# A change to a kernel

A Trainium2 kernel in Tile for eight cores. Each change is traced through the code before it is run; then its result is given, and at the end why.

## The inputs

From the reference program:

~~~python
D_MODEL = 1024
BATCH = 1
SEQ = 256
DEPTH = 2
N_HEADS = 8
KV_HEADS = 2
GROUP = N_HEADS // KV_HEADS
HEAD_DIM = 64
Q_DIM = N_HEADS * HEAD_DIM
KV_DIM = KV_HEADS * HEAD_DIM
WINDOW = 128
BLOCK = 128
NUM_BUCKETS = 32
MAX_DISTANCE = 128
CONV_DIM = 512
CONV_WIDTH = 31
N_BRANCHES = 2
GATE_DIM = N_BRANCHES * D_MODEL
IN_DIM = Q_DIM + 2 * KV_DIM + 2 * CONV_DIM + GATE_DIM
D_FF = 2816
PLE_DIM = 256
NEG_INF = -1e9
kernel_name = "hybrid_gated_swa_conformer_encoder"
_drawn_inputs = setup_float32
def setup_float32(seed: int = 0) -> dict:
    key = jax.random.key(0)
    ks = jax.random.split(key, 26)
    f32 = jnp.float32
    def w(k, shape, fan_in):
        return jax.random.normal(k, shape, f32) * (fan_in ** -0.5)
    def gain(k, shape):
        return 1.0 + 0.02 * jax.random.normal(k, shape, f32)
    L, D = DEPTH, D_MODEL
    return {
        "x": jax.random.normal(ks[0], (BATCH, SEQ, D), f32),
        "p": jax.random.normal(ks[1], (DEPTH, BATCH, SEQ, PLE_DIM), f32),
        "rel_bias": 0.1 * jax.random.normal(ks[2], (NUM_BUCKETS, N_HEADS), f32),
        "norm_ffn1": gain(ks[3], (L, D)),
        "w_ffn1_in": w(ks[4], (L, D, 2 * D_FF), D),
        "w_ffn1_out": w(ks[5], (L, D_FF, D), D_FF),
        "norm_mix": gain(ks[6], (L, D)),
        "w_in": w(ks[7], (L, D, IN_DIM), D),
        "q_norm": gain(ks[8], (L, HEAD_DIM)),
        "k_norm": gain(ks[9], (L, HEAD_DIM)),
        "sink": 0.5 * jax.random.normal(ks[10], (L, N_HEADS), f32),
        "conv_w": w(ks[11], (L, CONV_WIDTH, CONV_DIM), CONV_WIDTH),
        "conv_b": 0.02 * jax.random.normal(ks[12], (L, CONV_DIM), f32),
        "conv_ln_g": gain(ks[13], (L, CONV_DIM)),
        "conv_ln_b": 0.02 * jax.random.normal(ks[14], (L, CONV_DIM), f32),
        "w_attn_out": w(ks[15], (L, Q_DIM, D), Q_DIM),
        "w_conv_out": w(ks[16], (L, CONV_DIM, D), CONV_DIM),
        "w_o": w(ks[17], (L, D, D), D),
        "norm_ffn2": gain(ks[18], (L, D)),
        "w_ffn2_in": w(ks[19], (L, D, 2 * D_FF), D),
        "w_ffn2_out": w(ks[20], (L, D_FF, D), D_FF),
        "norm_pe": gain(ks[21], (L, D)),
        "w_pe_gate": w(ks[22], (L, D, D), D),
        "w_pe_proj": w(ks[23], (L, PLE_DIM, D), PLE_DIM),
    }
def setup_float32(seed=0):
    import zlib
    import numpy as np
    out = dict(_drawn_inputs(seed))
    spreads = {}
    factors = {'rel_bias': 8.0,
     'norm_ffn1': 5.686,
     'norm_mix': 6.101,
     'q_norm': 8.0,
     'k_norm': 8.0,
     'sink': 8.0,
     'conv_b': 14.215,
     'conv_ln_g': 18.909,
     'conv_ln_b': 24.563,
     'norm_ffn2': 6.232,
     'norm_pe': 64.0}
    for name, (base, spread) in spreads.items():
        noise = np.random.default_rng([zlib.crc32(name.encode()), seed]).standard_normal(out[name].shape)
        drawn = base * np.exp(spread * noise) if base else spread * noise
        out[name] = __import__('jax').numpy.asarray(drawn.astype(out[name].dtype))
    for name, factor in factors.items():
        out[name] = (out[name] * factor).astype(out[name].dtype)
    return out
def setup_inputs():
    return {k: jnp.asarray(v).astype(jnp.bfloat16) for k, v in setup_float32(0).items()}
~~~

## The kernel

This version passes the check below. Parts that the changes do not touch are left out, as marked.

~~~python
# ... lines 1 to 4 stand in the diff
BF = mybir.dt.bfloat16
H16 = mybir.dt.float16
ACTF = mybir.ActivationFunctionType
OP = mybir.AluOpType
AX = mybir.AxisListType
G = [list(range(8))]
AXES = ("core_a", "core_b", "hbm")
NEG = -1.0e9
L = 2
D = 1024
FF = 352
# ... lines 16 to 23 stand in the diff
    return {
        "w_ffn1_out": (None, AXES, None),
        "w_ffn2_out": (None, AXES, None),
        "conv_w": (None, None, AXES),
        "conv_b": (None, AXES),
# ... lines 29 to 31 left out
def bucket_ranges():
# ... lines 33 to 39 left out
    for b, lo, hi in large:
        res.append((b, -hi, -lo))
        res.append((16 + b, lo, hi))
    return res
def kernel(tc, ins, outs):
    nc = tc.nc
    out = outs[0]
    with (
        tc.sbuf_pool(name="const", bufs=1) as cp,
        tc.sbuf_pool(name="wts", bufs=1) as wp,
        tc.sbuf_pool(name="acts", bufs=1) as ap_,
        tc.sbuf_pool(name="tmp", bufs=2) as tp,
# ... lines 52 to 58 stand in the diff
        def big(name):
            return pp.tile([128, 512], F32, name=name, tag="big", bufs=3)
        def wide(name, dt=F32, w=512):
            return pp.tile([128, w], dt, name=name, tag="fo", bufs=2)
        def small(name, w=256):
# ... lines 64 to 72 stand in the diff
        grow = cp.tile([80, 128], BF, name="grow")
        gsrc = [ins[n].rearrange("l (k p) -> (l k) p", p=128)
                for n in ("norm_ffn1", "norm_mix", "norm_ffn2", "norm_pe", "conv_ln_g", "conv_ln_b")]
        goff = [0, 16, 32, 48, 64, 72, 80]
        def ld_g(i, eng):
            load(grow[goff[i]:goff[i + 1], :], gsrc[i], eng)
        ld_g(0, nc.sync)
# ... lines 80 to 168 stand in the diff
        nc.vector.memset(bd[0:64, 0:64], 1.0 / 64.0)
# ... lines 170 to 179 stand in the diff
        nc.vector.tensor_copy(i2[:], ident[:])
        nc.vector.tensor_copy(i2[0:64, 64:128], ident[0:64, 0:64])
        nc.vector.tensor_copy(i2[64:128, 0:64], ident[64:128, 64:128])
        xT = [ap_.tile([128, 8, 8, C], H16, name=f"xT_{h}") for h in range(NH)]
        tps, sqs, rs0 = [], [], []
        for h in range(NH):
            t = wide(f"tps{h}", BF, 1024)
            for k in range(8):
                nc.tensor.transpose(t[:, k * 128:(k + 1) * 128], xt[:, h, k * 128:(k + 1) * 128], ident[:])
            tps.append(t)
            if h == 0:
                gps0 = tpt("gps0", 96, BF)
                nc.tensor.transpose(gps0[:, 0:16], grow[0:16, :], ident[0:16, 0:16])
                g0 = cp.tile([128, 16], F32, name="g0")
                nc.vector.tensor_scalar_mul(g0[:], gps0[:, 0:16], C2 / 8.0)
            v = t[:].rearrange("p (k r c) -> p k r c", k=8, c=C)
            for q in range(2):
                nc.vector.tensor_tensor(
                    xT[h][:, :, 4 * q:4 * q + 4, :].rearrange("p r k c -> p k r c"), v[:, 4 * q:4 * q + 4],
                    g0[:, 4 * q:4 * q + 4].unsqueeze(2).unsqueeze(3).to_broadcast([128, 4, 8, C]), OP.mult)
            sq = tp.tile([128, 8, 128], BF, name="sq0")
            nc.scalar.activation(sq[:], t[:].rearrange("p (k t) -> p k t", k=8), ACTF.Square)
            sqs.append(sq)
        def x_stats_mm(h):
# ... lines 204 to 213 stand in the diff
            nc.vector.tensor_copy(rbf[:], rb[:])
            for b, lo, hi in bucket_ranges():
                n = hi - lo + 1
                nc.vector.tensor_copy(strip[0:1, lo + 255:hi + 256], rbf[:, b:b + 1].to_broadcast([1, n]))
            sdr = dp.tile([1, 512], BF, name="sdr")
            load(sdr[:], strip[0:1, :], nc.gpsimd)
            toep = cp.tile([128, 384], BF, name="toep")
            base = sdr[:]
# ... lines 222 to 239 stand in the diff
            inc = cc.remote_dma_broadcast_einops(dst, src, remote_sem=sem, **kw)
            cc.wait_inc(sem, inc, acquire=[dst_tile[:]])
        class Ffn:
            def __init__(self, l, which, h, u, rs):
                self.wi, self.wo = W[f"f{which}i", l], W[f"f{which}o", l]
                self.u, self.rs, self.ps, self.gu, self.b = u, rs, {}, {}, {}
                self.hid = tp.tile([128, 3, T], H16, name="hid")
            def mm(self, m, parts=(0, 1), ks=range(8)):
                rows = 128 if m < 2 else 96
                if m not in self.ps:
                    self.ps[m] = big("gu")
                for s in parts:
                    for k in ks:
                        nc.tensor.matmul(self.ps[m][0:rows, s * T:(s + 1) * T],
                                         self.wi[:, k, s * FF + m * 128:s * FF + m * 128 + rows],
                                         self.u[:, :, k, :], start=(k == 0 and s == 0), stop=(k == 7 and s == 1))
            def scale(self, m):
                rows = 128 if m < 2 else 96
                gu = tp.tile([128, 2, T], H16, name="gu")
                nc.vector.tensor_tensor(
                    gu[0:rows].rearrange("p s (r c) -> p s r c", c=C),
                    self.ps[m][0:rows, 0:2 * T].rearrange("p (s r c) -> p s r c", s=2, c=C),
                    self.rs[0:rows].unsqueeze(1).to_broadcast([rows, 2, 8, C]), OP.mult)
                th = tp.tile([128, T], H16, name="th")
                nc.scalar.activation(th[0:rows], gu[0:rows, 0, :], ACTF.Tanh, scale=0.5)
                b = tp.tile([128, T], H16, name="fb")
                nc.vector.scalar_tensor_tensor(b[0:rows], gu[0:rows, 0, :], 1.0 / 16.0, gu[0:rows, 1, :], OP.mult, OP.mult)
                self.gu[m], self.b[m] = th, b
            def hidden(self, m):
                rows = 128 if m < 2 else 96
                nc.vector.scalar_tensor_tensor(self.hid[0:rows, m, :], self.gu[m][0:rows], 1.0, self.b[m][0:rows],
                                               OP.add, OP.mult)
            def out(self, m):
                rows = 128 if m < 2 else 96
                if m == 0:
                    self.po = [wide("fo") for _ in range(2)]
                for d in range(8):
                    nc.tensor.matmul(self.po[d // 4][:, (d % 4) * T:(d % 4 + 1) * T],
                                     self.wo[0:rows, m, d * 128:(d + 1) * 128], self.hid[0:rows, m, :],
                                     start=(m == 0 and d % 4 == 0), stop=(m == 2 and d % 4 == 3))
            def send(self, cc, sem, recv):
                snd = tp.tile([128, 8, 8, C], H16, name="snd", bufs=2)
                for q in range(2):
# ... lines 283 to 292 stand in the diff
            r = new_res(h)
            nc.vector.scalar_tensor_tensor(r[:], ps, scale, res[h][:], OP.mult, OP.add)
            res[h] = r
        def reduce_mm(h, recv):
            ps = small("red")
            for s in range(8):
                nc.tensor.matmul(ps[:, 0:T], ident[:], recv[:, s, :], start=(s == 0), stop=(s == 7))
            return ps[:, 0:T].rearrange("p (k c) -> p k c", c=C)
        def scaled(h, g):
            hg = tp.tile([128, 8, C], H16, name="hg")
            nc.vector.tensor_tensor(hg[:], res[h][:], g.unsqueeze(2).to_broadcast([128, 8, C]), OP.mult)
            return hg
        def send_u(cc, hg, u, sem):
            xchg(cc, u, u[:].rearrange("p r k c -> p r (k c)"), hg[:].rearrange("p k c -> p (k c)"), sem, "ag")
        def squares(h):
            sq = tp.tile([128, 8, C], BF, name="sq")
            nc.scalar.activation(sq[:], res[h][:], ACTF.Square)
            return sq
        def stat_mm(sql):
            ps = small("ms")
            for i, sq in enumerate(sql):
                for k in range(8):
                    nc.tensor.matmul(ps[:, i * C:(i + 1) * C], ones_d[:], sq[:, k, :], start=(k == 0), stop=(k == 7))
            return ps
# ... lines 317 to 324 stand in the diff
            return ap.rearrange("p (h r c) -> p h r c", h=NH, c=C)
        def sview(snd, slot):
            return snd[:, :, slot, :].rearrange("p r (h c) -> p h r c", h=NH)
        class Mix:
            def __init__(self, l, u, s2):
                self.l, self.u, self.s2 = l, u, s2
                self.win = W["win", l]
                self.qk, self.vg, self.gp = big("qk"), big("vg"), big("gp")
                self.spec = dict(qk=(self.qk, 0, 0, 128), gat=(self.vg, 256, 256, 64), vv=(self.vg, 0, 128, 128),
                                 g0=(self.gp, 0, 320, 128), g1=(self.gp, 256, 448, 128))
                self.rsj = tp.tile([128, 256], F32, name="rsj", bufs=1)
                self.msb = tp.tile([128, 256], BF, name="msb", bufs=1)
                self.snd = tp.tile([128, 8, 4, 32], H16, name="msnd", bufs=1)
            def proj(self, which, h):
                ps, o, lo, n = self.spec[which]
                for k in range(8):
                    nc.tensor.matmul(ps[0:n, o + h * T:o + (h + 1) * T], self.win[:, k, lo:lo + n], self.u[h][:, :, k, :],
                                     start=(k == 0), stop=(k == 7))
# ... lines 343 to 345 left out
            def finish(self, cc, sem, recv):
                l, snd, rsj, proj = self.l, self.snd, self.rsj, self.proj
                qk, vv, gat = self.qk[:, 0:256], self.vg[:, 0:256], self.vg[:, 256:512]
                proj("qk", 1)
                sq = tp.tile([128, 256], BF, name="qsq", bufs=1)
# ... lines 351 to 353 left out
                ms = small("qms")
                nc.tensor.matmul(ms[:], epsm[:], self.msb[:], start=True, stop=False)
                nc.tensor.matmul(ms[:], bd[:], sq[:], start=False, stop=True)
                lg = tp.tile([128, 256], F32, name="lg", bufs=1)
                nc.scalar.activation(lg[:], ms[:], ACTF.Ln)
                rs = tp.tile([128, 256], F32, name="qrs", bufs=1)
# ... lines 360 to 399 left out
                for j in range(2):
                    mx = tp.tile([128, 3], F32, name="mx")
# ... lines 402 to 418 left out
                for j in range(2):
                    mx = mxs[j]
                    nc.vector.reciprocal(mx[:, 2:3], mx[:, 1:2])
                    pn = tp.tile([128, 256], H16, name="pn")
                    nc.vector.tensor_scalar_mul(pn[:], pes[j][:, 0:256], mx[:, 2:3])
                    conv(range(8 * j, 8 * j + 8))
                    tps = tpt("ptp", 256)
                    for kj in range(2):
                        nc.tensor.transpose(tps[:, kj * 128:(kj + 1) * 128], pn[:, kj * 128:(kj + 1) * 128], ident16[:])
                    nc.vector.tensor_copy(pT_[:, :, j * 128:(j + 1) * 128], tps[:].rearrange("p (a b) -> p a b", a=2))
                nc.scalar.activation(sview(snd, 1), hview(cv[:]), ACTF.Identity, bias=cT[:, 32 + l:33 + l])
                ops = small("ops")
# ... lines 431 to 439 stand in the diff
            om = tp.tile([128, 4, 32], H16, name="om", bufs=1)
            nc.vector.tensor_copy(om[0:64], rv[0:64, 0:8:2, 0, :])
            nc.vector.tensor_copy(om[64:128], rv[64:128, 1:8:2, 0, :])
            st = small("cst")
            for s in range(8):
                nc.tensor.matmul(st[:, 0:32], ones_d[:], rv[:, s, 1, :], start=(s == 0), stop=(s == 7))
            for s in range(8):
                nc.tensor.matmul(st[:, 32:64], ones_d[:], sq[:, s, :], start=(s == 0), stop=(s == 7))
            ya = small("ya")
            for d in range(8):
                for k in range(4):
                    nc.tensor.matmul(ya[:, d * 32:(d + 1) * 32], W["wao", l][:, k, d * 128:(d + 1) * 128], om[:, k, :],
                                     start=(k == 0), stop=(k == 3))
            mean = tp.tile([128, 32], F32, name="mean", bufs=1)
            nc.vector.tensor_copy(mean[:], st[:, 0:32])
            m2 = tp.tile([128, 32], F32, name="m2", bufs=1)
            nc.vector.tensor_tensor(m2[:], mean[:], mean[:], OP.mult)
            s2e = tp.tile([128, 32], F32, name="s2e", bufs=1)
            nc.vector.tensor_scalar(s2e[:], st[:, 32:64], 16.0, 1e-5, OP.mult, OP.add)
            var = tp.tile([128, 32], F32, name="var", bufs=1)
            nc.vector.tensor_tensor(var[:], s2e[:], m2[:], OP.subtract)
            rs = tp.tile([128, 32], F32, name="crs", bufs=1)
            dd = tp.tile([128, 4, 32], F32, name="dd", bufs=1)
            dg = tp.tile([128, 4, 32], F32, name="dg", bufs=1)
            for e in range(2):
# ... lines 465 to 471 stand in the diff
            zb = tp.tile([128, 4, 32], F32, name="zb", bufs=1)
# ... lines 473 to 482 stand in the diff
            def wo_mm(x, ks, first, last):
                for k in ks:
                    for d in range(8):
                        nc.tensor.matmul(ps[:, d * 32:(d + 1) * 32], W["wo", l][:, k, d * 128:(d + 1) * 128], x[:, k, :],
                                         start=(first and k == 0 and d == 0), stop=(last and k == 7 and d == 7))
            wo_mm(m1, range(8), True, False)
            yc = small("yc")
            m2c = tp.tile([128, 8, 32], H16, name="m2c", bufs=1)
# ... lines 491 to 493 left out
                        nc.tensor.matmul(yc[:, d * 32:(d + 1) * 32], W["wco", l][:, k, d * 128:(d + 1) * 128], cs[:, k, :],
                                         start=(k == 0), stop=(k == 3))
# ... lines 496 to 502 left out
        def pe_proj(l):
            ps = small("prj")
            for d in range(8):
                for k in range(2):
                    nc.tensor.matmul(ps[:, d * 32:(d + 1) * 32], W["wpp", l][:, k, d * 128:(d + 1) * 128], pT[:, l, k, :],
                                     start=(k == 0), stop=(k == 1))
# ... lines 509 to 511 left out
        def pe_mm(l, hg):
            ps = small("zps")
            for d in range(8):
                for k in range(8):
                    nc.tensor.matmul(ps[:, d * C:(d + 1) * C], W["wpg", l][:, k, d * 128:(d + 1) * 128], hg[:, k, :],
                                     start=(k == 0), stop=(k == 7))
            return ps
        def pe_end(l, h, ps, st, prj, out_):
            z = tp.tile([128, 8, C], F32, name="pz")
            nc.vector.tensor_tensor(z[:], ps[:, 0:T].rearrange("p (k c) -> p k c", c=C),
                                    st[:, 0, :].unsqueeze(1).to_broadcast([128, 8, C]), OP.mult)
            sg = tp.tile([128, 8, C], F32, name="pe_s")
            nc.scalar.activation(sg[:], z[:], ACTF.Tanh, scale=0.5)
            q = tp.tile([128, 8, C], F32, name="pq")
# ... lines 526 to 533 stand in the diff
                return [ap_.tile(shape, dt, name=f"{nm}_{l}{h}", tag=f"{nm}_{h}") for h in range(NH)]
            r1 = bufs("r1", [128, 8, 8 * C])
            u2 = bufs("u2", [128, 8, 8, C])
            s2 = bufs("s2", [128, 8, 2, C], F32)
            rm = ap_.tile([128, 8, 4, 32], H16, name=f"rm_{l}", tag="rm")
            u3 = bufs("u3", [128, 8, 8, C])
            s3 = ap_.tile([128, 8, 1, 2 * C], F32, name=f"s3_{l}", tag="s3")
            r2 = bufs("r2", [128, 8, 8 * C])
            u4 = None if last else bufs("u4", [128, 8, 8, C])
            s4 = bufs("s4", [128, 8, 1, C], F32)
            sems = {}
            def sem(t):
                return sems[id(t)]
            def block(tiles):
                return tc.collective(replica_groups=G, shared_outs=[t[:] for t in tiles], sems=len(tiles))
            def opened(cc, tiles):
                sems.update(zip((id(t) for t in tiles), cc.sems))
# ... lines 551 to 587 stand in the diff
                        nc.tensor.transpose(xps[:, k * 32:(k + 1) * 32], xo[:, k * 128:(k + 1) * 128], ident[0:32, 0:32])
                    for h in range(NH):
# ... lines 590 to 599 stand in the diff
                    gps = tpt("gps", 96, BF)
                    nc.tensor.transpose(gps[:, 0:80], grow[:], ident[0:80, 0:80])
                    gT = cp.tile([128, 80], F32, name="gT")
                    nc.vector.tensor_scalar_mul(gT[:, 0:48], gps[:, 0:48], C2 / 8.0)
                    nc.vector.tensor_scalar_mul(gT[:, 48:64], gps[:, 48:64], C2 / 64.0)
                    nc.vector.tensor_scalar_mul(gT[:, 64:72], gps[:, 64:72], C2)
# ... lines 606 to 642 stand in the diff
                            o = (2 * ll + k) * 32
                            nc.tensor.transpose(pps[:, o:o + 32], po[:, ll, k * 128:(k + 1) * 128], ident[0:32, 0:32])
                    pT = cp.tile([128, L, 2, 32], BF, name="pT")
                    nc.vector.tensor_copy(pT[:].rearrange("p l k c -> p (l k c)"), pps[:])
                mx = Mix(l, u2, s2)
                mx.proj("qk", 0)
# ... lines 649 to 683 stand in the diff
                opened(cc, r2 + ([] if last else u4 + s4))
                fa = Ffn(l, 2, 0, u3[0], s3[:, :, 0, 0:C])
                for m in range(3):
                    fa.mm(m)
                    fa.scale(m)
# ... lines 689 to 719 stand in the diff
                        pe_end(l, h, ps, st, prj, o)
                        fps = wide("fps", BF, 1024)
                        p0, p1 = 32 * h, 32 * h + C
                        for k in range(8):
                            nc.tensor.transpose(fps[p0:p1, k * 128:(k + 1) * 128], o[:, k, :], ident[:])
                        fs = tp.tile([128, D], BF, name="fsn")
                        nc.scalar.copy(fs[p0:p1, 0:512], fps[p0:p1, 0:512])
                        nc.vector.tensor_copy(fs[p0:p1, 512:1024], fps[p0:p1, 512:1024])
# ... lines 728 to 753 stand in the diff
~~~

## The check

Each version is built for the chip and then run in the instruction-level simulator with its race detector on. The run must end, and the outputs must be finite and agree with the reference within bounds. A version can fail by a data race, a semaphore race, a deadlock, NaN or inf, wrong values, a read of memory that it has not written, or a refusal by the build. The simulator fills memory that was never written with NaN and refuses most reads of bytes that still belong to an earlier tile. Tile gives a tile its slot at its first write; tiles of one tag take their slots in the order in which the code first writes them, while other ready work may be reordered; a deadlock over slots is found when the kernel is built. The race detector takes semaphore waits and drains, with what follows from them, as order. Queue order serves between TensorE's matmuls and transposes, except in the row-tile case below; on another engine it does not order a compute instruction's write after an earlier compute instruction's read, whatever the distance. It also counts as data races, when nothing orders them, two engines on one PSUM bank and 32-partition quadrant, reads included; two matmuls from different row tiles of one tiling mode into one bank and quadrant; and two Pool instructions in which different Q7 cores both read or both write the same 16 partitions, the cores being counted from each operand's start partition. A wait on an engine's compute instruction covers its earlier compute instructions. Most reads of SBUF or PSUM bytes last written under another tensor's name are refused, padding included.

## Change 1, to the kernel above

~~~diff
--- before.py
+++ after.py
@@ -1,4 +1,3 @@
-import math
 from concourse import bass, mybir
 from concourse.masks import make_identity
 F32 = mybir.dt.float32
@@ -16,8 +15,6 @@
 NH = 2
 T = 256 // NH
 C = T // 8
-DEPTH_Q = 3
-FREE_Q = 11
 C2, K1, K0 = 0.37550057, -3.33447552, 4.99758791
 MAGIC = 0x5F375A86
 def input_shard_spec():
@@ -52,7 +49,7 @@
         tc.psum_pool(name="ps", bufs=2) as pp,
         tc.tile_pool(name="dr", bufs=1, space=bass.MemoryType.DRAM) as dp,
         tc.manual_schedule(engines={mybir.EngineType.PE, mybir.EngineType.Activation, mybir.EngineType.DVE,
-                                    mybir.EngineType.SP}),
+                                    mybir.EngineType.SP, mybir.EngineType.Pool}),
     ):
         def load(dst, src, eng=None):
             return (eng or nc.sync).dma_start(out=dst, in_=src)
@@ -64,9 +61,13 @@
             return pp.tile([128, w], F32, name=name, tag="sm", bufs=2)
         def tpt(name, w, dt=H16):
             return pp.tile([128, w], dt, name=name, tag="tp", bufs=1)
-        nc.scalar.preload_act_table_set("natural_log_exp_and_others")
+        nc.scalar.preload_act_table_set("exp_and_others")
         ident = cp.tile([128, 128], BF, name="ident")
         make_identity(nc, ident[:])
+        flip = cp.tile([128, 128], BF, name="flip")
+        nc.gpsimd.memset(flip[:], 0.0)
+        nc.gpsimd.affine_select(out=flip[:], in_=flip[:], compare_op=OP.not_equal, fill=1.0, base=-127,
+                                pattern=[[1, 128]], channel_multiplier=1)
         xt = cp.tile([128, 2, D], BF, name="xt")
         for j in range(2):
             load(xt[:, j, :], ins["x"][0, j * 128:(j + 1) * 128, :])
@@ -80,89 +81,83 @@
         pid = nc.sync.partition_id()
         kv = pid // 4
         W = {}
-        chain = []
-        def wload(dst, src):
-            d = load(dst, src)
-            if len(chain) >= FREE_Q:
-                tc.add_manual_dep(
-                    d.ins, chain[-DEPTH_Q].ins.name,
-                    mybir.DependencyInfo(mybir.DependencyClass.Sync, mybir.DependencyReason.DATA),
-                    reason="bounded load queue")
-            chain.append(d)
+        PIECES = {}
+        def gated(name, l, lo, hi, gate):
+            for i, (dst, src) in enumerate(PIECES[name, l][lo:hi]):
+                d = load(dst, src)
+                if i == 0 and gate is not None:
+                    tc.add_manual_dep(
+                        d.ins, gate.ins.name,
+                        mybir.DependencyInfo(mybir.DependencyClass.Sync, mybir.DependencyReason.DATA),
+                        reason="weights queue behind the exchange")
         def w_cols(name, key, layer, pieces, width, nk=8):
             t = wp.tile([128, 8, width], BF, name=f"{name}{layer}", tag=name, bufs=1)
             src = ins[key][layer]
+            lst = []
             for k in range(0, 8, nk):
                 o = 0
                 for start, w in pieces:
-                    wload(t[:, k:k + nk, o:o + w],
-                          src[k * 128:(k + nk) * 128, bass.ds(start, w)].rearrange("(k p) f -> p k f", p=128))
+                    lst.append((t[:, k:k + nk, o:o + w],
+                                src[k * 128:(k + nk) * 128, bass.ds(start, w)].rearrange("(k p) f -> p k f", p=128)))
                     o += w
-            W[name, layer] = t
-        def w_rows(name, key, layer, kt, nk=1):
+            W[name, layer], PIECES[name, layer] = t, lst
+        def w_rows(name, key, layer, kt, nk=2):
             t = wp.tile([128, kt, D], BF, name=f"{name}{layer}", tag=name, bufs=1)
             src = ins[key][layer]
             full = src.shape[0] // 128
+            lst = []
             for k in range(0, full, nk):
                 n = min(nk, full - k)
-                wload(t[:, k:k + n, :], src[k * 128:(k + n) * 128, :].rearrange("(k p) f -> p k f", p=128))
+                lst.append((t[:, k:k + n, :], src[k * 128:(k + n) * 128, :].rearrange("(k p) f -> p k f", p=128)))
             if full < kt:
                 rem = src.shape[0] - full * 128
-                wload(t[0:rem, full, :], src[full * 128:, :])
-            W[name, layer] = t
-        def ld_f1i(l):
-            w_cols("f1i", "w_ffn1_in", l, [(pid * FF, FF), (pid * FF + 2816, FF)], 2 * FF, 2)
-        def ld_f1o(l):
-            w_rows("f1o", "w_ffn1_out", l, 3)
-        def ld_win(l):
-            w_cols("win", "w_in", l, [(pid * 64, 64), (kv * 64 + 512, 64), (pid * 64 + 768, 64),
-                                      (kv * 64 + 640, 64), (pid * 64 + 1280, 64), (pid * 256 + 1792, 256)], 576)
-        def ld_mixout(l):
-            w_rows("wao", "w_attn_out", l, 4)
-            w_rows("wco", "w_conv_out", l, 4)
-            w_rows("wo", "w_o", l, 8)
-        def ld_f2(l):
-            w_cols("f2i", "w_ffn2_in", l, [(pid * FF, FF), (pid * FF + 2816, FF)], 2 * FF, 4)
-            w_rows("f2o", "w_ffn2_out", l, 3)
-        def ld_pe(l):
-            w_rows("wpp", "w_pe_proj", l, 2)
-            w_rows("wpg", "w_pe_gate", l, 8)
-        ld_f1i(0)
+                lst.append((t[0:rem, full, :], src[full * 128:, :]))
+            W[name, layer], PIECES[name, layer] = t, lst
+        def declare(name, l):
+            if name in ("f1i", "f2i"):
+                w_cols(name, f"w_ffn{name[1]}_in", l, [(pid * FF, FF), (pid * FF + 2816, FF)], 2 * FF,
+                       2 if (name, l) == ("f1i", 0) else 4)
+            elif name == "win":
+                w_cols("win", "w_in", l, [(pid * 64, 64), (kv * 64 + 512, 64), (pid * 64 + 768, 64),
+                                          (kv * 64 + 640, 64), (pid * 64 + 1280, 64), (pid * 256 + 1792, 256)], 576)
+            else:
+                key, kt = dict(f1o=("w_ffn1_out", 3), f2o=("w_ffn2_out", 3), wao=("w_attn_out", 4), wco=("w_conv_out", 4),
+                               wo=("w_o", 8), wpp=("w_pe_proj", 2), wpg=("w_pe_gate", 8))[name]
+                w_rows(name, key, l, kt)
+        def fetch(name, l, gate=None, lo=0, hi=99):
+            if (name, l) not in W:
+                declare(name, l)
+            gated(name, l, lo, hi, gate)
+        fetch("f1i", 0)
         xo = cp.tile([32, D], BF, name="xo")
         for h in range(NH):
             load(xo[h * C:(h + 1) * C, :], ins["x"][0, bass.ds(pid * C + h * T, C), :])
-        ld_f1o(0)
+        fetch("f1o", 0)
         crow = cp.tile([36, 128], BF, name="crow")
         nc.vector.memset(crow[:], 0.0)
+        cflat = ins["conv_w"].rearrange("l k c -> l (k c)")
+        for l in range(L):
+            load(crow[15 * l:15 * l + 15, :], cflat[l, 0:1920].rearrange("(j p) -> j p", p=128), nc.gpsimd)
+        load(crow[30:32, 0:64], cflat[:, 1920:1984], nc.gpsimd)
+        for s in range(2):
+            load(crow[32:34, 64 * s:64 * s + 64], ins["conv_b"][:, :], nc.gpsimd)
+        load(crow[34:36, 0:64], ins["q_norm"][:, :], nc.gpsimd)
+        load(crow[34:36, 64:128], ins["k_norm"][:, :], nc.gpsimd)
         rb = cp.tile([1, 32], BF, name="rb")
         load(rb[:], ins["rel_bias"].rearrange("a b -> b a"), nc.gpsimd)
-        ld_g(1, nc.gpsimd)
-        for l in range(L):
-            flat = ins["conv_w"][l].rearrange("k c -> (k c)")
-            load(crow[16 * l:16 * l + 15, :], flat[0:1920].rearrange("(j p) -> j p", p=128), nc.gpsimd)
-            load(crow[16 * l + 15:16 * l + 16, 0:64], flat[1920:1984].unsqueeze(0), nc.gpsimd)
-            for s in range(2):
-                load(crow[32 + l:33 + l, 64 * s:64 * s + 64], ins["conv_b"][l:l + 1, :], nc.gpsimd)
-            load(crow[34 + l:35 + l, 0:64], ins["q_norm"][l:l + 1, :], nc.gpsimd)
-            load(crow[34 + l:35 + l, 64:128], ins["k_norm"][l:l + 1, :], nc.gpsimd)
-        for i in range(2, 6):
+        for i in range(1, 6):
             ld_g(i, nc.gpsimd)
         sinkb = cp.tile([128, L], BF, name="sinkb")
         load(sinkb[:], ins["sink"].rearrange("l o -> o l").to_broadcast([128, L]), nc.gpsimd)
-        ld_win(0)
+        fetch("win", 0)
         po = cp.tile([32, L, 256], BF, name="po")
         for h in range(NH):
             load(po[h * C:(h + 1) * C, :, :],
                  ins["p"][:, 0, bass.ds(pid * C + h * T, C), :].rearrange("l t d -> t l d"))
-        ld_mixout(0)
-        ld_f2(0)
-        ld_pe(0)
         def const(name, v, w=1, dt=F32):
             t = cp.tile([128, w], dt, name=name)
             nc.vector.memset(t[:], v)
             return t
-        eps6 = const("eps6", 1e-6)
-        lns = const("lns", math.log(8.0 / C2))
         ones_d = const("ones_d", 1.0 / 1024.0, 128, BF)
         epsm = const("epsm", 1e-6 * (C2 / 8.0) ** 2 / 128.0, 128, BF)
         bd = const("bd", 0.0, 128, BF)
@@ -170,10 +165,6 @@
         nc.vector.memset(bd[64:128, 64:128], 1.0 / 64.0)
         strip = const("strip", NEG, 512, BF)
         cpads = [const(f"cpad{l}", 0.0, 288, H16) for l in range(L)]
-        flip = cp.tile([128, 128], BF, name="flip")
-        nc.gpsimd.memset(flip[:], 0.0)
-        nc.gpsimd.affine_select(out=flip[:], in_=flip[:], compare_op=OP.not_equal, fill=1.0, base=-127,
-                                pattern=[[1, 128]], channel_multiplier=1)
         ident16 = cp.tile([128, 128], H16, name="ident16")
         nc.vector.tensor_copy(ident16[:], ident[:])
         i2 = cp.tile([128, 128], BF, name="i2")
@@ -204,10 +195,12 @@
             ms = small("ms0")
             for k in range(8):
                 nc.tensor.matmul(ms[:, 0:T], ones_d[:], sqs[h][:, k, :], start=(k == 0), stop=(k == 7))
-            lg = tp.tile([128, T], F32, name="lg0", bufs=1)
-            nc.scalar.activation(lg[:], ms[:, 0:T], ACTF.Ln, bias=eps6[:])
-            r = tp.tile([128, 8, C], F32, name=f"rs0_{h}", bufs=1)
-            nc.scalar.activation(r[:].rearrange("p r c -> p (r c)"), lg[:], ACTF.Exp, scale=-0.5, bias=lns[:])
+            return ms
+        def x_scale(ms):
+            x = tp.tile([128, T], F32, name="ms0e", bufs=1)
+            nc.vector.tensor_scalar_add(x[:], ms[:, 0:T], 1e-6)
+            r = tp.tile([128, 8, C], F32, name=f"rs0_{len(rs0)}", bufs=1)
+            rsqrt_to(r[:].rearrange("p r c -> p (r c)"), x[:], T, 3, "rx", 1)
             rs0.append(r)
         def bias_strip():
             rbf = cp.tile([1, 32], F32, name="rbf")
@@ -222,18 +215,18 @@
             load(toep[:], bass.AP(base.tensor, base.offset, [[1, 128], [1, 384]]), nc.gpsimd)
             return toep
         I32 = mybir.dt.int32
-        def rsqrt_to(out_, x, n, shift, nm):
-            sh = tp.tile([128, n], I32, name=f"{nm}_s")
+        def rsqrt_to(out_, x, n, shift, nm, b=2):
+            sh = tp.tile([128, n], I32, name=f"{nm}_s", bufs=b)
             nc.vector.tensor_single_scalar(sh[:], x.bitcast(I32), 1, OP.arith_shift_right)
-            y = tp.tile([128, n], F32, name=f"{nm}_y")
+            y = tp.tile([128, n], F32, name=f"{nm}_y", bufs=b)
             nc.vector.tensor_scalar(y[:].bitcast(I32), sh[:], -1.0, float(MAGIC + (shift << 23)), OP.mult, OP.add)
-            m = tp.tile([128, n], F32, name=f"{nm}_m")
+            m = tp.tile([128, n], F32, name=f"{nm}_m", bufs=b)
             nc.vector.tensor_tensor(m[:], y[:], y[:], OP.mult)
-            a = tp.tile([128, n], F32, name=f"{nm}_a")
+            a = tp.tile([128, n], F32, name=f"{nm}_a", bufs=b)
             nc.vector.scalar_tensor_tensor(a[:], m[:], 0.25 ** shift, x, OP.mult, OP.mult)
-            t = tp.tile([128, n], F32, name=f"{nm}_t")
+            t = tp.tile([128, n], F32, name=f"{nm}_t", bufs=b)
             nc.vector.scalar_tensor_tensor(t[:], a[:], K1, a[:], OP.add, OP.mult)
-            nc.vector.scalar_tensor_tensor(out_, t[:], K0, y[:], OP.add, OP.mult)
+            return nc.vector.scalar_tensor_tensor(out_, t[:], K0, y[:], OP.add, OP.mult)
         res = [None] * NH
         def xchg(cc, dst_tile, dst, src, sem, pat):
             kw = dict(repeat="R p f -> S p R f") if pat == "ag" else dict(rearrange="R p S f -> S p R f")
@@ -283,10 +276,11 @@
                     dst = snd[:, :, 4 * q:4 * q + 4, :].rearrange("p s e c -> p e s c")
                     src = self.po[q][:].rearrange("p (e s c) -> p e s c", e=4, c=C)
                     if q == 0:
-                        nc.scalar.copy(dst, src)
+                        nc.vector.tensor_copy(dst, src)
                     else:
-                        nc.vector.tensor_copy(dst, src)
+                        op = nc.scalar.copy(dst, src)
                 xchg(cc, recv, recv[:], snd[:].rearrange("p s k c -> p s (k c)"), sem, "a2a")
+                return op
         def new_res(h):
             return ap_.tile([128, 8, C], F32, name=f"res{h}", tag=f"res{h}", bufs=2)
         def add_res(h, ps, scale):
@@ -317,8 +311,8 @@
         def stat(ps, n, shift):
             st = tp.tile([128, 2, n], F32, name="st")
             nc.vector.tensor_scalar_add(st[:, 1, :], ps[:, 0:n], 1e-6)
-            rsqrt_to(st[:, 0, :], st[:, 1, :], n, shift, "rq")
-            return st
+            op = rsqrt_to(st[:, 0, :], st[:, 1, :], n, shift, "rq")
+            return st, op
         def send_s(cc, st, n, sbuf, sem):
             xchg(cc, sbuf, sbuf[:].rearrange("p r s c -> p r (s c)"), st[:, 0:n, :].rearrange("p s c -> p (s c)"), sem, "ag")
         def hview(ap):
@@ -431,9 +425,10 @@
                 for kj in range(2):
                     nc.tensor.matmul(ops[:], vs[:, kj, :, :].rearrange("p a b -> p (a b)"), pT_[:, kj, :],
                                      start=(kj == 0), stop=(kj == 1))
-                nc.vector.tensor_copy(sview(snd, 0), hview(ops[:]))
+                op = nc.vector.tensor_copy(sview(snd, 0), hview(ops[:]))
                 nc.scalar.preload_act_table_set("exp_and_others")
                 xchg(cc, recv, recv[:].rearrange("p r s c -> p r (s c)"), snd[:].rearrange("p r s c -> p r (s c)"), sem, "a2a")
+                return op
         def mix_out(l, rv):
             sq = tp.tile([128, 8, 32], H16, name="csq", bufs=1)
             nc.scalar.activation(sq[:], rv[:, :, 1, :], ACTF.Square, scale=0.25)
@@ -465,7 +460,11 @@
                 p0, p1 = 64 * e, 64 * e + 64
                 nc.vector.tensor_tensor(dd[p0:p1], rv[p0:p1, e:8:2, 1, :],
                                         mean[p0:p1, :].unsqueeze(1).to_broadcast([64, 4, 32]), OP.subtract)
-            rsqrt_to(rs[:], var[:], 32, 0, "rc")
+            def gv(ap):
+                return ap.rearrange("p (s e c) -> p s e c", e=2, c=32)
+            m1 = tp.tile([128, 8, 32], H16, name="m1", bufs=1)
+            nc.vector.tensor_tensor(m1[:].rearrange("p (s e) c -> p s e c", e=2), gv(ya[:]), rv[:, 0:4, 2:4, :], OP.mult)
+            rsqrt_to(rs[:], var[:], 32, 0, "rc", 1)
             nc.vector.tensor_tensor(dg[:], dd[:], gT[:, 64 + 4 * l:68 + 4 * l].unsqueeze(2).to_broadcast([128, 4, 32]), OP.mult)
             z = tp.tile([128, 4, 32], F32, name="z", bufs=1)
             nc.vector.tensor_tensor(z[:], dg[:], rs[:].unsqueeze(1).to_broadcast([128, 4, 32]), OP.mult)
@@ -473,10 +472,6 @@
             nc.vector.tensor_tensor(zb[:], z[:], gT[:, 72 + 4 * l:76 + 4 * l].unsqueeze(2).to_broadcast([128, 4, 32]), OP.add)
             sg = tp.tile([128, 4, 32], F32, name="zs", bufs=1)
             nc.scalar.activation(sg[:], zb[:], ACTF.Tanh, scale=0.5)
-            def gv(ap):
-                return ap.rearrange("p (s e c) -> p s e c", e=2, c=32)
-            m1 = tp.tile([128, 8, 32], H16, name="m1", bufs=1)
-            nc.vector.tensor_tensor(m1[:].rearrange("p (s e) c -> p s e c", e=2), gv(ya[:]), rv[:, 0:4, 2:4, :], OP.mult)
             cs = tp.tile([128, 4, 32], H16, name="cs", bufs=1)
             nc.vector.scalar_tensor_tensor(cs[:], sg[:], 1.0, zb[:], OP.add, OP.mult)
             ps = small("hps")
@@ -526,8 +521,7 @@
             nc.vector.scalar_tensor_tensor(q[:], sg[:], 1.0, prj[:, :, h * C:(h + 1) * C], OP.add, OP.mult)
             nc.vector.tensor_tensor(out_[:], q[:], res[h][:], OP.add)
             res[h] = out_
-        u, us = xT, None
-        fa = None
+        u = xT
         for l in range(L):
             last = l + 1 == L
             def bufs(nm, shape, dt=H16):
@@ -551,37 +545,44 @@
             tiles = r1 + u2 + s2 + [rm] + u3 + [s3]
             with block(tiles) as cc:
                 opened(cc, tiles)
-                def rsv(h):
-                    return rs0[h][:] if l == 0 else us[h][:, :, 0, :]
                 if l == 0:
                     fa = Ffn(l, 1, 0, u[0], None)
                     for kc in range(0, 8, 2):
                         for m in range(3):
                             fa.mm(m, ks=range(kc, kc + 2))
-                        if kc == 2 or kc == 4:
-                            x_stats_mm(kc // 2 - 1)
-                    nc.scalar.preload_act_table_set("exp_and_others")
+                        if kc == 2:
+                            ms0 = x_stats_mm(0)
+                        if kc == 4:
+                            ms1 = x_stats_mm(1)
+                            cps = tpt("cps", 36, BF)
+                            nc.tensor.transpose(cps[:], crow[:], ident[0:36, 0:36])
+                    x_scale(ms0)
                     toep = bias_strip()
-                    fa.rs = rsv(0)
+                    cT = cp.tile([128, 36], F32, name="cT")
+                    nc.vector.tensor_copy(cT[:], cps[:])
+                    qkg = cp.tile([128, L], F32, name="qkg")
+                    nc.vector.tensor_copy(qkg[:], cT[:, 34:36])
+                    nc.vector.tensor_scalar_mul(qkg[0:64, :], cT[0:64, 34:36], 0.125)
+                    cw = [cp.tile([128, 16, 128], BF, name=f"cw{ll}") for ll in range(L)]
+                    def conv_taps(ll, js, eng):
+                        for j in js:
+                            c = 15 * ll + j if j < 15 else 30 + ll
+                            eng.tensor_scalar_mul(cw[ll][:, j, :], i2[:], cT[:, c:c + 1])
+                    conv_taps(0, range(8), nc.gpsimd)
+                    fa.rs = rs0[0][:]
                     for m in range(3):
                         fa.scale(m)
                         if m:
                             fa.hidden(m - 1)
                     fa.hidden(2)
-                else:
-                    fa = Ffn(l, 1, 0, u[0], rsv(0))
-                    for m in range(3):
-                        fa.mm(m)
-                        fa.scale(m)
-                        if m:
-                            fa.hidden(m - 1)
-                    fa.hidden(2)
-                fb = Ffn(l, 1, 1, u[1], rsv(1))
-                if l == 0:
+                    x_scale(ms1)
+                    fb = Ffn(l, 1, 1, u[1], rs0[1][:])
                     fb.mm(0)
+                    fb.mm(1)
                 for m in range(3):
                     fa.out(m)
-                fa.send(cc, sem(r1[0]), r1[0])
+                gate = fa.send(cc, sem(r1[0]), r1[0])
+                fetch("wao", l, gate, 0, 1)
                 if l == 0:
                     xps = tpt("xps", 256, BF)
                     for k in range(8):
@@ -590,10 +591,9 @@
                         r = new_res(h)
                         nc.vector.tensor_copy(r[:], xps[:].rearrange("p (k c) -> p k c", c=32)[:, :, h * C:(h + 1) * C])
                         res[h] = r
-                else:
-                    fb.mm(0)
                 fb.scale(0)
-                fb.mm(1)
+                if l:
+                    fb.mm(1)
                 fb.scale(1)
                 fb.hidden(0)
                 if l == 0:
@@ -606,37 +606,26 @@
                     nc.vector.tensor_copy(gT[:, 72:80], gps[:, 72:80])
                     def gain(norm, l):
                         return gT[:, 16 * norm + 8 * l:16 * norm + 8 * l + 8]
+                pr = reduce_mm(0, r1[0])
                 fb.mm(2)
-                pr = reduce_mm(0, r1[0])
                 add_res(0, pr, 4.0)
                 hg = scaled(0, gain(1, l))
                 send_u(cc, hg, u2[0], sem(u2[0]))
+                fb.hidden(1)
                 fb.scale(2)
-                fb.hidden(1)
                 sqa = squares(0)
                 fb.hidden(2)
                 fb.out(0)
                 pm = stat_mm([sqa])
                 fb.out(1)
-                st = stat(pm, C, 3)
+                fb.out(2)
+                gate = fb.send(cc, sem(r1[1]), r1[1])
+                nc.scalar.preload_act_table_set("natural_log_exp_and_others")
+                st, _ = stat(pm, C, 3)
                 send_s(cc, st, 2, s2[0], sem(s2[0]))
-                fb.out(2)
-                fb.send(cc, sem(r1[1]), r1[1])
-                nc.scalar.preload_act_table_set("natural_log_exp_and_others")
-                if not last:
-                    ld_f1i(l + 1)
-                    ld_f1o(l + 1)
+                fetch("wao", l, gate, 1, 2)
                 if l == 0:
-                    cps = tpt("cps", 36, BF)
-                    nc.tensor.transpose(cps[:], crow[:], ident[0:36, 0:36])
-                    cT = cp.tile([128, 36], F32, name="cT")
-                    nc.vector.tensor_copy(cT[:], cps[:])
-                    qkg = cp.tile([128, L], F32, name="qkg")
-                    nc.vector.tensor_copy(qkg[:], cT[:, 34:36])
-                    nc.vector.tensor_scalar_mul(qkg[0:64, :], cT[0:64, 34:36], 0.125)
-                    cw = [cp.tile([128, 16, 128], BF, name=f"cw{ll}") for ll in range(L)]
-                    for j in range(16):
-                        nc.vector.tensor_scalar_mul(cw[0][:, j, :], i2[:], cT[:, j:j + 1])
+                    conv_taps(0, range(8, 16), nc.vector)
                     pps = tpt("pps", 128, BF)
                     for ll in range(L):
                         for k in range(2):
@@ -649,35 +638,36 @@
                 mx.proj("gat", 0)
                 mx.scales(0)
                 mx.proj("vv", 0)
-                mx.proj("g0", 0)
                 pr = reduce_mm(1, r1[1])
                 add_res(1, pr, 4.0)
                 hg = scaled(1, gain(1, l))
                 send_u(cc, hg, u2[1], sem(u2[1]))
                 sqb = squares(1)
+                mx.proj("g0", 0)
+                pm = stat_mm([sqb])
                 mx.proj("g1", 0)
-                pm = stat_mm([sqb])
-                st = stat(pm, C, 3)
+                st, gate = stat(pm, C, 3)
                 send_s(cc, st, 2, s2[1], sem(s2[1]))
-                mx.finish(cc, sem(rm), rm)
+                fetch("wco", l, gate)
+                fetch("wo", l)
+                gate = mx.finish(cc, sem(rm), rm)
+                fetch("f2i", l, gate)
+                fetch("f2o", l)
+                fetch("wpp", l)
                 if not last:
-                    ld_win(l + 1)
-                    for j in range(16):
-                        nc.gpsimd.tensor_scalar_mul(cw[1][:, j, :], i2[:], cT[:, 16 + j:17 + j])
+                    conv_taps(1, range(16), nc.vector)
                 mix_out(l, rm)
-                if not last:
-                    ld_mixout(l + 1)
                 sql = []
                 for h in range(NH):
                     hg = scaled(h, gain(2, l))
                     send_u(cc, hg, u3[h], sem(u3[h]))
                     sql.append(squares(h))
                 pm = stat_mm(sql)
-                st = stat(pm, 2 * C, 3)
+                st, gate = stat(pm, 2 * C, 3)
                 send_s(cc, st, 1, s3, sem(s3))
+                fetch("wpg", l, gate)
                 prj = pe_proj(l)
             fin = wp.tile([128, 8, D], BF, name="fin", tag="wo", bufs=1) if last else None
-            tiles = r2 + ([fin] if last else u4 + s4)
             with tc.collective(replica_groups=G, shared_outs=[t[:] for t in r2] + (
                     [fin[32 * h:32 * h + C] for h in range(NH)] if last else [t[:] for t in u4 + s4]),
                     sems=2 * NH + (0 if last else NH)) as cc:
@@ -689,31 +679,33 @@
                     if m:
                         fa.hidden(m - 1)
                 fa.hidden(2)
+                fb = Ffn(l, 2, 1, u3[1], s3[:, :, 0, C:2 * C])
+                fb.mm(0)
                 for m in range(3):
                     fa.out(m)
-                fa.send(cc, sem(r2[0]), r2[0])
-                fb = Ffn(l, 2, 1, u3[1], s3[:, :, 0, C:2 * C])
-                fb.mm(0)
+                gate = fa.send(cc, sem(r2[0]), r2[0])
+                if not last:
+                    fetch("f1i", l + 1, gate)
                 fb.scale(0)
                 fb.mm(1)
                 fb.scale(1)
                 fb.hidden(0)
+                pr = reduce_mm(0, r2[0])
                 fb.mm(2)
-                pr = reduce_mm(0, r2[0])
                 add_res(0, pr, 4.0)
                 hga = scaled(0, gain(3, l))
+                fb.hidden(1)
                 fb.scale(2)
-                fb.hidden(1)
                 sqa = squares(0)
                 fb.hidden(2)
                 fb.out(0)
                 pm = stat_mm([sqa])
                 fb.out(1)
-                st = stat(pm, C, 6)
                 fb.out(2)
-                fb.send(cc, sem(r2[1]), r2[1])
+                gate = fb.send(cc, sem(r2[1]), r2[1])
                 if not last:
-                    ld_f2(l + 1)
+                    fetch("f1o", l + 1, gate)
+                st, _ = stat(pm, C, 6)
                 def tail(h, st, ps):
                     if last:
                         o = tp.tile([128, 8, C], BF, name="fin")
@@ -728,26 +720,44 @@
                         inc = cc.remote_dma_broadcast_einops(
                             fin[p0:p1], fs[p0:p1], remote_sem=cc.sems[NH + h], repeat="R p f -> S p R f")
                         cc.wait_inc(cc.sems[NH + h], inc, acquire=[fin[p0:p1]])
-                    else:
-                        pe_end(l, h, ps, st, prj, new_res(h))
-                        hg = scaled(h, gain(0, l + 1))
-                        send_u(cc, hg, u4[h], sem(u4[h]))
-                        sq = squares(h)
-                        pm = stat_mm([sq])
-                        st = stat(pm, C, 3)
-                        send_s(cc, st, 1, s4[h], sem(s4[h]))
+                        return None
+                    pe_end(l, h, ps, st, prj, new_res(h))
+                    hg = scaled(h, gain(0, l + 1))
+                    send_u(cc, hg, u4[h], sem(u4[h]))
+                    return squares(h)
+                def tail_stat(h, sq):
+                    pm = stat_mm([sq])
+                    st, gate = stat(pm, C, 3)
+                    send_s(cc, st, 1, s4[h], sem(s4[h]))
+                    return gate
                 zp = pe_mm(l, hga)
-                tail(0, st, zp)
+                sq = tail(0, st, zp)
+                if not last:
+                    gate = tail_stat(0, sq)
+                    fetch("win", l + 1, gate)
                 pr = reduce_mm(1, r2[1])
                 add_res(1, pr, 4.0)
                 hgb = scaled(1, gain(3, l))
                 sqb = squares(1)
                 zp = pe_mm(l, hgb)
                 pm = stat_mm([sqb])
-                st = stat(pm, C, 6)
-                tail(1, st, zp)
-                if not last:
-                    ld_pe(l + 1)
-                u, us = u4, s4
+                st, _ = stat(pm, C, 6)
+                if last:
+                    tail(1, st, zp)
+                else:
+                    fa = Ffn(l + 1, 1, 0, u4[0], s4[0][:, :, 0, :])
+                    fa.mm(0)
+                    sq = tail(1, st, zp)
+                    fa.scale(0)
+                    fa.mm(1)
+                    tail_stat(1, sq)
+                    fa.scale(1)
+                    fa.hidden(0)
+                    fa.mm(2)
+                    fa.scale(2)
+                    fa.hidden(1)
+                    fa.hidden(2)
+                    fb = Ffn(l + 1, 1, 1, u4[1], s4[1][:, :, 0, :])
+                    fb.mm(0)
         for h in range(NH):
             nc.sync.dma_start(out=out[0, h * T:(h + 1) * T, :].rearrange("(r p) f -> p r f", p=C), in_=fin[32 * h:32 * h + C])
~~~

### Trace

1. Hunks in order.
 - Imports and constants: `math`, `DEPTH_Q`, `FREE_Q` go.
 - `manual_schedule` gains Pool.
 - The first activation set becomes `exp_and_others`; `flip` moves up.
 - `chain`/`wload`/`ld_*` become `PIECES`/`gated`/`declare`/`fetch` on SP; `w_rows` takes two row tiles per load.
 - `crow` rows are renumbered; `eps6` and `lns` go.
 - `x_stats_mm` now returns its PSUM tile, and `x_scale` uses `rsqrt_to`, which gains `b` and returns its last instruction.
 - `send`, `stat` and `finish` return an instruction; the `send` copies swap engines.
 - `m1` moves up in `mix_out`.
 - In block 1 the statistics, `cps`, `cT` and `cw[0]` move earlier, with eight taps on Pool; `cw[1]` moves to DVE.
 - In block 2 the loads are gated, `tail` splits off `tail_stat`, and the next layer's `fa` and `fb.mm(0)` run early.

2. Row map of `crow`. Does every tap find its column? `conv_w` per core is [2,31,64], so 1984 values per layer, of which 1920 = 15 x 128. Layer 0 fills rows 0 to 14 and layer 1 fills 15 to 29. `crow[30:32, 0:64]` takes 1920:1984, and its upper half stays at the memset zero. `c = 15 * ll + j if j < 15 else 30 + ll` gives 0, 7, 14, 30 for ll=0 at j=0, 7, 14, 15, and 15, 22, 29, 31 for ll=1. Bias stays at 32+l and the norms at 34:36. All 36 rows are written before the transpose, so the map agrees.

3. Does `x_scale` give the old number? Old: exp(-0.5 ln(ms+1e-6) + ln(8/C2)) = 8/(C2 sqrt(ms+1e-6)). New: y is about 8/sqrt(x), `0.25 ** shift` = 1/64 brings a = y*y*x/64 near 1, and (a*a + K1*a + K0)*y is the quadratic step divided by C2. At a=1 the sum is 2.6636, or 1/0.3755. The value is the same. `rsqrt_to` is defined before `x_scale` is called. The `rx` tags and `ms0e` have one slot; the second call follows the first on the same engine, with every reader of the first earlier in the trace, so no slot cycle forms.

4. PSUM tags: `sm` has 2 slots. `ms0` and `ms1` fill both. The next first write is `red`, which needs `x_scale(ms0)`, earlier in the trace. `pm` then takes the slot of `ms1`, read by `x_scale(ms1)`. `stat(pm)` now stands after `fb.send`, with no `small` between. `red(1)` takes the slot freed by `add_res(0)`, and the next `pm` that of the first. In block 2 the sequence is red0, pm, zp0, tail pm, red1, zp1, pm, tail pm; each tile's reader precedes the second following first write.

5. The `tp` tag has one slot: gps0, cps, xps, gps, pps, then vps and ptp in `finish`. `cps` waits for the `g0` copy; `xps` waits for `tensor_copy(cT[:], cps[:])`, which DVE meets after `x_scale(ms0)` and the strip copies, none of which needs `xps`. `crow` loads are queued on Pool long before. It closes.

6. The `big` tag has 3 slots. Layer 0: fa 0, 1, 2, then fb 0 and 1 after fa.scale(0), (1), both earlier in the trace; fb 2 after fa.scale(2). Layer end: fa' 0 follows fb2's tiles, fa'.scale(0) precedes mm(1), and fb'.mm(0) takes the slot of fa' 0, already scaled. Then layer 1 has fb.scale(0), `if l: fb.mm(1)`, fb.scale(1), fb.mm(2): each group is written once in both layers.

7. The `fo` tag: tps0, tps1, fa.po, fb.po, then s0 and s1 in `finish`. `fb.send` still precedes the last layer's `fps`. The swapped copies read `po[0]` on DVE and `po[1]` on ACT, two banks, so no collision.

8. `tp` pairs: `th`, `gu`, `fb`. With hidden(1) now before scale(2), fewer tiles are live. At the layer end the order scale(0), scale(1), hidden(0), scale(2) frees a slot before the third tile. `hid` alternates over two slots, and fa2.out precedes the first fa'.hidden. `st`, `sq` and `hg` each have at most two live; `hga` is read by `pe_mm` before `hgb` reuses its slot.

9. Weights: is every piece loaded before use, and does SP block itself? `wao` has 4 row tiles, so 2 pieces, fetched as 0:1 and 1:2. `wo` and `wpg` give 4 pieces. `f1o` has 352 rows: one piece of two tiles and 96 rows. `Ffn(l + 1, ...)` reads W for f1i and f1o; both `fetch` calls stand earlier in block 2. The f1i slot frees at layer 0's fb.mm(2), win after `mx.finish`, wao/wco/wo after `mix_out(0)`, f2 after block 2's matmuls, wpg after both `pe_mm`. Each precedes the load in the trace. Each gate is an instruction already written, so SP waits only backwards. The old queue bound took no data wait with it: tile dependencies cover readers.

10. Early `fa'`: are `u4` and `s4` received first? `send_u` inside tail(0) does `cc.wait_inc(sem, inc, acquire=[dst_tile[:]])`, then `fa.mm(0)` reads `u4[0]`. `tail_stat(0)` precedes `fa.scale(0)`. `fb.mm(0)` follows tail(1), which acquires `u4[1]`; `s4[1]` is acquired in `tail_stat(1)` before the next block's fb.scale(0). The view `s4[0][:, :, 0, :]` is [128,8,C], the shape `scale` broadcasts.

11. Pool. Does fixed order stall it? `conv_taps(0, range(8), nc.gpsimd)` needs `cT` and `i2` from DVE; nothing DVE does before `cT` waits for a later Pool instruction. Operands are SBUF with a [128,1] scalar, so the Trainium skill's ban on GpSimd touching PSUM (PSUM — Partial Sum Buffer) is not met. All operands of Pool's compute instructions start at partition 0, so the core split is the same each time. Pool writes taps 0 to 7, DVE 8 to 15: disjoint bytes, both tracked before the matmuls.

12. Activation tables. Does a moved set leave a function out? The shared x statistics no longer use Ln or Exp. Tanh runs under `exp_and_others`; the log set is requested after `fb.send`, before `finish` takes Ln. The skill (ScalarE: Activation LUTs) says a pass loads the set an activation needs, so a stray one costs time only.

13. `mix_out`: `gv` is defined before the moved `m1`. It reads `ya` earlier, so `yc` gets its slot sooner. `rc` with one slot each is used once per layer.

14. Space: `rx` and `ms0e` add 6 x 512 B; `rc` drops five second slots of 128 B and `lg0` 512 B, about 2 KiB net. The full total cannot be formed from printed lines.

15. Nothing followed led to a failure. The riskiest new access is `fa.mm(0)` reading `u4[0]` inside the open block, closed by the `wait_inc` acquire in `send_u`. What is left is the left-out lines, where removed names or other callers cannot be checked, and Pool's fixed order inside the collectives. The forecast is a pass.

Verdict before the run: it passes the check (chance of passing: 82 in 100).

### Result

The version passed the check.

## Why change 1 passed

A near version read memory that it had not written, or went out of bounds:

~~~text
concourse.bass_interp.WorkerFailure: Worker process crashed during simulation: 1 (exit code 1), 2 (exit code 1), 3 (exit code 1), 4 (exit code 1), 5 (exit code 1), 6 (exit code 1), 7 (exit code 1), 8 (exit code 1)
Worker 1 raised ValueError: crow_146: access pattern [[1920, 2], [1, 1920]] at element offset 0, with 2-byte elements, spans bytes [0, 3840) of each partition, counted from the tensor's first byte there, but the tensor's bytes there are [0, 256). On trn2 a run past the end does not wrap into the next partition: it lands on whatever is allocated after the tensor in the same one. Keep the access inside the tensor, or allocate one tensor that covers the whole range
[cut]
~~~

From that version to this one:

~~~diff
--- before.py
+++ after.py
@@ -137,5 +137,6 @@
         nc.vector.memset(crow[:], 0.0)
         cflat = ins["conv_w"].rearrange("l k c -> l (k c)")
-        load(crow[0:30, :].rearrange("(l j) p -> l j p", l=L), cflat[:, 0:1920].rearrange("l (j p) -> l j p", p=128), nc.gpsimd)
+        for l in range(L):
+            load(crow[15 * l:15 * l + 15, :], cflat[l, 0:1920].rearrange("(j p) -> j p", p=128), nc.gpsimd)
         load(crow[30:32, 0:64], cflat[:, 1920:1984], nc.gpsimd)
         for s in range(2):
~~~

The place that could most easily have broken is the repacking of the convolution taps. Rows of `crow` are partitions, and both layers' taps now sit in one contiguous block of 30 partitions. The loop writes `crow[15 * l:15 * l + 15, :]`, that is 0:15 and 15:30, each a plain [15,128] operand whose partitions come from dim 0 alone. The tail then goes to 30:32, and `c = 15 * ll + j if j < 15 else 30 + ll` reads those same columns after the transpose.

The near version loaded both layers at once through `crow[0:30, :].rearrange("(l j) p -> l j p", l=L)`. Its later dim `j` steps whole partitions. The message prints the result as `[[1920, 2], [1, 1920]]`: two partitions, each running 1920 elements, 3840 bytes in a row of 256. The rule stands on the skill's SBUF and DMA pages (partitions come from dim 0; a later step stays in the row and hits what lies after it), and the message says the same. The `for l in range(L)` line removes that split of the partition dim.

Layer 1's early start also holds: the matmuls of `Ffn(l + 1, ...)` read `u4`, whose arrival `cc.wait_inc(sem, inc, acquire=[dst_tile[:]])` imposes on later reads of that buffer.

On a chip. No chip run of this version is shown, and a pass in the simulator leaves that open.

The trace in hindsight. Step 2 did most: it counted 1920 = 15 x 128 and showed all 36 rows filled and the tap rows matched by `c`. It did not test the SBUF side of the load for a later dim stepping partitions, which is where the near version failed.

Step 14 holds: `rsqrt_to` allocates `_s`, `_y`, `_m`, `_a`, `_t`, five tiles, so with `ms0e` six is right, and 3072 - 640 - 512 = 1920 B, less 8 B of data for the two [128,1] constants, is about 2 KiB.

Step 3 has a wrong number: at a=1 the sum 1 - 3.33447552 + 4.99758791 is 2.6631, not 2.6636. Since 1/0.37550057 is also 2.6631, its conclusion stands.

Step 1 is partly false where it says that the statistics and `cw[0]` move earlier in block 1. The `x_stats_mm` matmuls stay at `kc == 2` and `kc == 4`, their scaling moves later into `x_scale`, the first `stat(pm, C, 3)` moves behind `fb.send`, and only taps 0 to 7 of `cw[0]` are written earlier.

The pass settles the doubts in step 15 about left-out lines and Pool's order, for the simulator.

To carry over. When several small loads are merged or repacked into one SBUF tile, check that each load's SBUF operand walks partitions only through its leading dim, then match every row written to the column later read.
